# A change to a kernel

A Trainium2 kernel in Tile. Each change is traced through the code before it is run; then its result is given, and at the end why.

## The inputs

From the reference program:

~~~python
D_MODEL = 1024
BATCH = 1
SEQ = 512
DEPTH = 2
MEM_LEN = 256
HEAD_DIM = D_MODEL // 16
N_RET_HEADS = 8
N_ATT_HEADS = 8
RET_WIDTH = N_RET_HEADS * HEAD_DIM
ATT_WIDTH = N_ATT_HEADS * HEAD_DIM
MIX_WIDTH = RET_WIDTH + ATT_WIDTH
IN_WIDTH = 4 * RET_WIDTH + 3 * ATT_WIDTH
RET_CHUNK = 128
DILATED_PATTERNS = ((128, 1), (512, 4), (2048, 16))
ATT_BLOCK = 64
N_MEM_HEADS = 4
MEM_HEAD_DIM = D_MODEL // N_MEM_HEADS
PEER_HEADS = 8
PEER_N_KEYS = 128
PEER_N_EXPERTS = PEER_N_KEYS * PEER_N_KEYS
PEER_TOPK = 16
PEER_QUERY_DIM = 256
PEER_HALF = PEER_QUERY_DIM // 2
PEER_TOKEN_BLOCK = 128
RMS_EPS = 1e-6
NEG_INF = -1e30
kernel_name = 'hybrid_retention_dilated_peer_encoder'
_drawn_inputs = setup_inputs
def setup_inputs(seed: int = 0) -> dict:
    key = jax.random.key(seed)
    ks = jax.random.split(key, 20)
    f32 = jnp.float32
    def normal(k, shape, scale):
        return jax.random.normal(k, shape, f32) * scale
    def gain(k, shape):
        return 1.0 + 0.05 * jax.random.normal(k, shape, f32)
    base_logit = jnp.log(2.0 ** (5.0 + jnp.arange(N_RET_HEADS, dtype=f32)) - 1.0)
    return {
        'x': normal(ks[0], (BATCH, SEQ, D_MODEL), 1.0),
        'mem': normal(ks[1], (BATCH, MEM_LEN, D_MODEL), 1.0),
        'norm_mix': gain(ks[2], (DEPTH, D_MODEL)),
        'w_in': normal(ks[3], (DEPTH, D_MODEL, IN_WIDTH), D_MODEL ** -0.5),
        'ret_decay_logit': base_logit[None, None, :] + 0.1 * jax.random.normal(ks[4], (DEPTH, 2, N_RET_HEADS), f32),
        'ret_norm_gain': gain(ks[5], (DEPTH, RET_WIDTH)),
        'att_norm_gain': gain(ks[6], (DEPTH, ATT_WIDTH)),
        'w_out': normal(ks[7], (DEPTH, MIX_WIDTH, D_MODEL), MIX_WIDTH ** -0.5),
        'norm_mem': gain(ks[8], (DEPTH, D_MODEL)),
        'norm_mem_kv': gain(ks[9], (DEPTH, D_MODEL)),
        'w_mem_q': normal(ks[10], (DEPTH, D_MODEL, D_MODEL), D_MODEL ** -0.5),
        'w_mem_kv': normal(ks[11], (DEPTH, D_MODEL, 2 * D_MODEL), D_MODEL ** -0.5),
        'w_mem_o': normal(ks[12], (DEPTH, D_MODEL, D_MODEL), D_MODEL ** -0.5),
        'norm_ffn': gain(ks[13], (DEPTH, D_MODEL)),
        'peer_w_query': normal(ks[14], (DEPTH, D_MODEL, PEER_HEADS * PEER_QUERY_DIM), D_MODEL ** -0.5),
        'peer_sub_keys': normal(ks[15], (DEPTH, 2, PEER_N_KEYS, PEER_HALF), PEER_HALF ** -0.5),
        'peer_expert_down': normal(ks[16], (DEPTH, PEER_N_EXPERTS, D_MODEL), D_MODEL ** -0.5),
        'peer_expert_up': normal(ks[17], (DEPTH, PEER_N_EXPERTS, D_MODEL), (PEER_HEADS * PEER_TOPK) ** -0.5),
        'norm_final': gain(ks[18], (D_MODEL,)),
    }
def setup_inputs(seed=0):
    import zlib
    import numpy as np
    out = dict(_drawn_inputs(seed))
    spreads = {}
    factors = {'norm_mem': 8.0, 'norm_mem_kv': 5.764, 'norm_ffn': 4.888}
    for name, (base, spread) in spreads.items():
        noise = np.random.default_rng([zlib.crc32(name.encode()), seed]).standard_normal(out[name].shape)
        drawn = base * np.exp(spread * noise) if base else spread * noise
        out[name] = __import__('jax').numpy.asarray(drawn.astype(out[name].dtype))
    for name, factor in factors.items():
        out[name] = (out[name] * factor).astype(out[name].dtype)
    return out
~~~

## The kernel

This version passes the check below. Parts that the changes do not touch are left out, as marked.

~~~python
import math
from contextlib import ExitStack
import concourse.bass as bass
import concourse.tile as tile
from concourse import mybir
from concourse._compat import with_exitstack
F32 = mybir.dt.float32
F32R = mybir.dt.float32r
BF = mybir.dt.bfloat16
F16 = mybir.dt.float16
I32 = mybir.dt.int32
U32 = mybir.dt.uint32
U16 = mybir.dt.uint16
AF = mybir.ActivationFunctionType
OP = mybir.AluOpType
AX = mybir.AxisListType.X
PSUM = bass.MemoryType.PSUM
DRAM = bass.MemoryType.DRAM
D = 1024
S = 512
L = 2
NB = 4
KT = 8
MEM = 256
NK = 128
NE = NK * NK
SLOTS = 128
HD = 64
EPS = 1e-6
WREL = 896
SIZES = [16, 8, 5, 4, 3, 2, 2, 2]
NCAND = 50
GSC = 4096.0
ND = 384
TB = 16
OB = 8
GI = 8
QB = 3
CB = 10
LAG = 24
EMIT = (2,)
TCK = {"schedule_with_timeline_sim": True}
RB = 3
CA = 3
A4 = 3
B2 = 3
WR = 4
KH = 7
AH = 5
NOW = 1
FP = ((0, 1, 0), (1, 1, 1))
GA = 1
GSTEP = 2
SIDE = 262
class Kernel:
    def __init__(self, ctx, tc, a, out):
        self.ctx, self.tc, self.nc, self.a, self.out = ctx, tc, tc.nc, a, out
    def pool(self, st, name, bufs=1, space=None, side=None):
        kw = {"reuse_waits": "tile"} if space is None else {"space": space}
        if side:
            kw["side"] = side
        return st.enter_context(self.tc.tile_pool(name=name, bufs=bufs, **kw))
    def bcast_rows(self, dst, src, offset, n):
        ap = bass.AP(tensor=src.tensor, offset=src.offset + offset, ap=[[0, 128], [1, n]])
        self.nc.sync.dma_start(dst, ap)
    def rstd(self, pool, ss, n, width):
        nc = self.nc
        v = pool.tile([128, width], F32, name="rs_v", bufs=2)
        nc.vector.tensor_scalar(v, ss, 1.0 / n, EPS, op0=OP.mult, op1=OP.add)
        yi = pool.tile([128, width], I32, name="rs_y", bufs=2)
# ... lines 71 to 73 left out
        b = pool.tile([128, width], F32, name="rs_b", bufs=2)
        for _ in range(3):
# ... lines 76 to 79 left out
    def norm_rows(self, pool, xs, gain, keep=None, tag=("nr_h", 2)):
        nc = self.nc
        for i, x in enumerate(xs):
            h = (keep or {}).get(i)
            if h is None:
                h = pool.tile([128, D], F32, name=tag[0], bufs=tag[1])
            ss = pool.tile([128, 1], F32, name="nr_ss", bufs=2)
            nc.scalar.activation(h, x, AF.Square, accum_out=ss)
            r = self.rstd(pool, ss, D, 1)
            nc.vector.scalar_tensor_tensor(h, x, r, gain, op0=OP.mult, op1=OP.mult)
            yield i, h
    def split(self, hi, lo, src):
        self.nc.scalar.activation(hi, src, AF.Copy)
        self.nc.vector.tensor_sub(lo, src, hi)
    def to_T(self, h, out, col, out2=None, col2=0):
        nc = self.nc
        for g in range(2):
            pt = self.ps.tile([128, 4, 128], F32, name="t", bufs=2)
            for k in range(4):
                kk = 4 * g + k
                nc.tensor.transpose(pt[:, k, :], h[:, kk * 128:(kk + 1) * 128], self.ident)
            self.parts(out, (slice(4 * g, 4 * g + 4), slice(col, col + 128)), pt)
            if out2:
                self.parts(out2, (slice(4 * g, 4 * g + 4), slice(col2, col2 + 128)), pt)
    def parts(self, out, at, src):
        o = [t[:, at[0], at[1]] for t in out]
        if len(o) == 2:
            self.split(*o, src)
        else:
            self.nc.scalar.activation(o[0], src, AF.Copy)
    def wload(self, src):
        raw = self.wp.tile([128, D], F32, name="w_raw", bufs=WR)
        self.nc.sync.dma_start(raw if len(src.shape) == 2 else raw.rearrange("p (a b) -> p a b", a=src.shape[1]), src)
        return raw
    def wsplit(self, src, pool=None):
        raw = self.wload(src)
        hi = (pool or self.wp).tile([128, D], F32R, name="w_hi", bufs=2 if pool else 3)
        lo = (pool or self.wp).tile([128, D], F32R, name="w_lo", bufs=2 if pool else 3)
        self.split(hi, lo, raw)
        return hi, lo
    def weights(self, w, c0, full):
        for g in range(2):
            src = w[g * 512:(g + 1) * 512, c0:c0 + 256].rearrange("(k p) c -> p k c", p=128)
            parts = (self.wload(src),) if full else self.wsplit(src)
            yield [t.rearrange("p (k c) -> p k c", k=4) for t in parts]
    def proj_T(self, *args):
        for _ in self.proj_T_steps(*args):
            pass
    def proj_N(self, *args):
        for _ in self.proj_N_steps(*args):
            pass
    def proj_T_steps(self, w, c0, ncols, hT, T, evac):
        nc = self.nc
        pairs = ((0, 0), (0, 1), (1, 0)) if len(hT) == 2 else ((0, 0),)
        for u in range(ncols // 256):
            wt = list(self.weights(w, c0 + u * 256, len(hT) == 1))
            for s in range(2):
                ps = self.ps.tile([128, 512], F32, name="pj", bufs=2)
# ... lines 138 to 143 left out
    def proj_N_steps(self, w, c0, ncols, hT, blocks, evac):
        nc = self.nc
        pairs = ((0, 0), (0, 1), (1, 0)) if len(hT) == 2 else ((0, 0),)
        for u in range(ncols // 256):
            wt = list(self.weights(w, c0 + u * 256, len(hT) == 1))
            for i in range(blocks):
                ps = self.ps.tile([128, 512], F32, name="pj", bufs=2)
# ... lines 151 to 157 left out
    def setup(self):
# ... lines 159 to 162 left out
        self.ps = self.pool(self.ctx, "psum", space=PSUM)
        self.ident = c.tile([128, 128], F32, name="ident")
        self.iota_r = c.tile([128, NK, OB], F16, name="iota_r")
        self.iota_c = c.tile([128, NCAND, 16], F16, name="iota_c")
        with ExitStack() as st:
            t = self.pool(st, "setup", side="right")
            jp = t.tile([128, 128], I32, name="jp", bufs=2)
            nc.gpsimd.iota(jp, pattern=[[1, 128]], base=0, channel_multiplier=-1)
            nc.vector.tensor_scalar(self.ident, jp, 0.0, None, op0=OP.is_equal)
            jp = t.tile([128, 128], I32, name="jp", bufs=2)
            nc.gpsimd.iota(jp, pattern=[[1, 128]], base=0, channel_multiplier=0)
            iota = t.tile([128, 128], F32, name="iota")
# ... lines 175 to 178 left out
        for b in range(NB):
            t = self.xpool.tile([128, D], F32, name=f"x{b}")
            nc.sync.dma_start(t, a["x"][0, b * 128:(b + 1) * 128, :])
            self.x.append(t)
    def log_gamma(self, pool, l):
        nc = self.nc
        z = pool.tile([128, 16], F32, name="lg_z")
        self.bcast_rows(z, self.a["ret_decay_logit"], l * 16, 16)
        n = pool.tile([128, 16], F32, name="lg_n")
        nc.vector.tensor_scalar(n, z, -1.0, None, op0=OP.mult)
        nc.vector.tensor_tensor(n, z, n, op=OP.min)
        e = pool.tile([128, 16], F32, name="lg_e")
        nc.scalar.activation(e, n, AF.Exp)
        s = pool.tile([128, 16], F32, name="lg_s")
# ... lines 193 to 195 left out
        s2 = pool.tile([128, 16], F32, name="lg_s2")
        nc.vector.tensor_mul(s2, s, s)
        p = pool.tile([128, 16], F32, name="lg_p")
# ... lines 199 to 203 left out
        lg = pool.tile([128, 16], F32, name="lg")
        nc.vector.scalar_tensor_tensor(lg, z, 0.0, p, op0=OP.min, op1=OP.add)
        return lg
    def q_stack(self, sb, p, scale):
        nc = self.nc
        q = sb.tile([128, 2, S], F32R, name="Q", bufs=QB)
        lo = sb.tile([128, S], F32R, name="qlo", bufs=2)
        for j in range(2):
            r = slice(64 * j, 64 * j + 64)
            nc.scalar.activation(q[r, j, :], p[r, :], AF.Copy, scale=scale)
            nc.vector.scalar_tensor_tensor(lo[r, :], p[r, :], scale, q[r, j, :], op0=OP.mult, op1=OP.subtract)
            o = slice(64 - 64 * j, 128 - 64 * j)
            nc.scalar.dma_start(q[o, j, :].bitcast(F32), lo[r, :].bitcast(F32))
        return q
    def k_stack(self, sb, p, scale):
        nc = self.nc
        hi = sb.tile([128, 2, S], F32R, name="K1", bufs=QB)
        lo = sb.tile([128, 2, S], F32R, name="K2", bufs=QB)
        for j in range(2):
            r = slice(64 * j, 64 * j + 64)
            o = slice(64 - 64 * j, 128 - 64 * j)
            nc.scalar.activation(hi[r, j, :], p[r, :], AF.Copy, scale=scale)
            nc.scalar.dma_start(hi[o, j, :].bitcast(F32), hi[r, j, :].bitcast(F32))
            nc.vector.scalar_tensor_tensor(lo[r, j, :], p[r, :], scale, hi[r, j, :], op0=OP.mult, op1=OP.subtract)
            nc.scalar.dma_start(lo[o, j, :].bitcast(F32), lo[r, j, :].bitcast(F32))
        return hi, lo
    def heads(self, sb, w, cq, ck, hT, sq, sk):
        for u in range(2):
            qs, ks = [], []
            self.proj_T(w, cq + u * 256, 256, hT, S, lambda ct, p: qs.append(self.q_stack(sb, p, sq)))
            self.proj_T(w, ck + u * 256, 256, hT, S, lambda ct, p: ks.append(self.k_stack(sb, p, sk)))
            for c in range(2):
                for j in range(2):
                    yield 4 * u + 2 * c + j, qs[c][:, j, :], [k[:, j, :] for k in ks[c]]
    def norm_heads(self, sb, cat, gain, g, silu=None):
# ... lines 239 to 241 left out
        sq = sb.tile([128, NB, 256], F32, name="nr_h", bufs=2)
        nc.scalar.activation(sq, v, AF.Square)
        ss = sb.tile([128, 16], F32, name="hss", bufs=2)
# ... lines 245 to 251 left out
    def mix(self, l, kvp):
        nc, a, ps = self.nc, self.a, self.ps
        with ExitStack() as st:
# ... lines 255 to 258 left out
            relp = ea.tile([128, WREL], F16, name="relp")
            nc.sync.dma_start(relp, a["relpos"])
            reln = ea.tile([128, WREL], F16, name="reln")
            nc.sync.dma_start(reln, a["relneg"])
            gain = sb.tile([128, D], F32, name="gain")
            self.bcast_rows(gain, a["norm_mix"], l * D, D)
            hT = (sb.tile([128, KT, S], F32R, name="T_hi"), sb.tile([128, KT, S], F32R, name="T_lo"))
# ... lines 266 to 268 left out
            def N_out(c0, silu=False):
                t = ea.tile([128, NB, 512], F32, name="rv", bufs=2)
                def evac(i, c, p):
                    o = t[:, i, c:c + 256]
                    if silu:
                        nc.scalar.activation(o, p, AF.Exp, scale=-1.0)
                        nc.vector.tensor_scalar(o, o, 1.0, None, op0=OP.add)
                        nc.vector.reciprocal(o, o)
                        nc.vector.tensor_mul(o, p, o)
                    else:
                        nc.scalar.activation(o, p, AF.Copy)
# ... lines 280 to 282 left out
            cat = sb.tile([128, NB, D], F32, name="cat")
            for h, q, ks in self.heads(ea, w, 0, 512, hT, 1.0, HD ** -0.5):
                dm = ea.tile([128, WREL], F32, name="dm", bufs=2)
# ... lines 286 to 289 left out
                for kb in range(NB):
                    s = ps.tile([128, 512], F32, name="s", bufs=2)
                    for i in range(2):
                        nc.tensor.matmul(s, ks[i][:, kb * 128:(kb + 1) * 128], q, start=(i == 0), stop=(i == 1))
                    pt = ea.tile([128, 512], F32, name="pt", bufs=5)
# ... lines 295 to 297 left out
                po = ps.tile([128, NB, HD], F32, name="og"[h % 2])
# ... lines 299 to 303 left out
            gcat = sb.tile([128, D], F32, name="gain")
# ... lines 305 to 310 left out
            den = sb.tile([128, 8, NB], F32, name="den")
            rden = sb.tile([128, 8, NB], F32, name="rden")
            for h, q, ks in self.heads(ea, w, 2048, 2560, hT, HD ** -0.5, 1.0):
                if h == KH:
                    kT = self.mem_norm(l, sb)
                bias = ea.tile([128, WREL], F32, name="dm", bufs=2)
                nc.sync.dma_start(bias, a["att_bias"][h])
                po = ps.tile([128, NB, HD], F32, name="og"[h % 2])
                for qb in range(NB):
                    s = ps.tile([128, 512], F32, name="s", bufs=2)
                    for i in range(2):
                        nc.tensor.matmul(s, q[:, qb * 128:(qb + 1) * 128], ks[i], start=(i == 0), stop=(i == 1))
                    p = ea.tile([128, 512], F32, name="p", bufs=3)
                    m = ea.tile([128, 2], F32, name="m", bufs=4)
# ... lines 325 to 328 left out
                    tp = ps.tile([128, 4, 128], F32, name="t", bufs=2)
                    for kb in range(NB):
                        nc.tensor.transpose(tp[:, kb, :], p[:, kb * 128:(kb + 1) * 128], self.ident)
                    pt = ea.tile([128, 4, 128], F32, name="pt", bufs=5)
# ... lines 333 to 349 left out
            cT = (cp.tile([128, KT, S], F32R, name="C_hi"), cp.tile([128, KT, S], F32R, name="C_lo"))
            for k in range(KT):
                pt = ps.tile([128, NB, 128], F32, name="t", bufs=2)
# ... lines 353 to 355 left out
            def ev_x(i, c, p):
                nc.vector.tensor_add(self.x[i][:, c:c + 256], p, self.x[i][:, c:c + 256])
# ... lines 358 to 361 left out
    def mem_norm(self, l, sb):
        nc, a = self.nc, self.a
        kT = sb.tile([128, KT, S], F32R, name="T_hi")
        kT = (kT[:, :, :MEM], kT[:, :, MEM:])
        t = sb.tile([128, 4, D], F32, name="T_lo")
        self.bcast_rows(t[:, 3, :], a["norm_mem_kv"], l * D, D)
        for i in range(2):
            x = t[:, i, :]
            nc.sync.dma_start(x, a["mem"][0, i * 128:(i + 1) * 128, :])
            ss = sb.tile([128, 1], F32, name="nr_ss", bufs=2)
# ... lines 372 to 376 left out
    def mem_kv(self, l, lp, hT):
        nc, a = self.nc, self.a
        self.mk = lp.tile([128, KT, MEM], F32, name="mk")
        self.mv = lp.tile([128, 2, D], F32, name="mv")
        def ev_k(ct, p):
            nc.scalar.activation(self.mk[:, ct, :], p, AF.Copy, scale=256 ** -0.5)
        self.proj_T(a["w_mem_kv"][l], 0, D, hT, MEM, ev_k)
        yield
        def ev_v(i, c, p):
            nc.scalar.activation(self.mv[:, i, c:c + 256], p, AF.Copy)
        self.proj_N(a["w_mem_kv"][l], D, D, hT, 2, ev_v)
    def tail(self, l, pair, sb, gp, lp):
        nc, a, ps = self.nc, self.a, self.ps
        xs = self.x[2 * pair:2 * pair + 2]
        gain = sb.tile([128, D], F32, name="a4", bufs=A4)
        self.bcast_rows(gain, a["norm_mem"], l * D, D)
        def operand(full, name):
            if full:
                return sb.tile([128, KT, 256], F32, name=name),
            return sb.tile([128, KT, 256], F32R, name="P_hi"), sb.tile([128, KT, 256], F32R, name="P_lo")
        hT = operand(FP[pair][0], "P_lo")
# ... lines 398 to 400 left out
        qT = gp.tile([128, KT, 256], F32, name="mq", bufs=2)
        def ev_q(ct, p):
            nc.scalar.activation(qT[:, ct, :], p, AF.Copy)
        yield from self.proj_T_steps(a["w_mem_q"][l], 0, D, hT, 256, ev_q)
        oT = operand(FP[pair][1], "P_hi")
        for hh in range(2):
            pT = sb.tile([128, 2, 2, 256], F32, name="a4", bufs=A4)
            for b in range(2):
                s = ps.tile([128, 2, 256], F32, name="s", bufs=2)
# ... lines 410 to 414 left out
                m = sb.tile([128, 8], F32, name="mm", bufs=4)
                nc.vector.reduce_max(m[:, 0:2], s, axis=AX)
                nc.vector.tensor_scalar(m[:, 2:4], m[:, 0:2], -1.0, None, op0=OP.mult)
                p = sb.tile([128, 2, 256], F32, name="b2", bufs=B2)
# ... lines 419 to 424 left out
                tp = ps.tile([128, 4, 128], F32, name="t", bufs=2)
# ... lines 426 to 429 left out
            for j in range(2):
                hd = 2 * hh + j
                po = ps.tile([128, 2, 256], F32, name="o", bufs=1)
# ... lines 433 to 439 left out
        def ev_x(i, c, p):
            nc.vector.tensor_add(xs[i][:, c:c + 256], p, xs[i][:, c:c + 256])
        yield from self.proj_N_steps(a["w_mem_o"][l], 0, D, oT, 2, ev_x)
        gain = sb.tile([128, D], F32, name="a4", bufs=A4)
        self.bcast_rows(gain, a["norm_ffn"], l * D, D)
        d = 2 * pair * 128
        inner = d + 256 <= ND
        hT = [t[:, :, d:d + 256] for t in self.hT] if inner else operand(FP[pair][2], "P_lo")
        keep = {}
        for i in range(2):
            b = 2 * pair + i
            if b * 128 >= ND:
                keep[i] = self.hn[b] = lp.tile([128, D], F32, name=f"hn{b}")
        for i, h in self.norm_rows(sb, xs, gain, keep, ("a4", A4)):
            b = 2 * pair + i
            self.to_T(h, hT, i * 128, self.hT if b * 128 < ND and not inner else None, b * 128)
        yield
        R = [Route(self, l, 2 * pair + i, gp, lp) for i in range(2)]
        self.routes += R
        q2 = {}
        def ev_p(ct, p):
            hd, c = divmod(ct, 2)
            if c == 0:
                q2[0] = sb.tile([128, 2, 256], F32, name="b2", bufs=B2)
# ... lines 464 to 466 left out
            for i in range(2):
                sc = ps.tile([128, 2, 128], F32, name="s", bufs=2)
# ... lines 469 to 471 left out
                wk = sb.tile([128, 2, 128], F32, name="b2", bufs=B2)
# ... lines 473 to 475 left out
    def top16(self, v, idx, src, wk):
        nc = self.nc
        nc.vector.max(v[:, 0:8], src)
        nc.vector.max_index(idx[:, 0:8], v[:, 0:8], src)
        nc.vector.match_replace(wk, v[:, 0:8], src, -3e38)
        nc.vector.max(v[:, 8:16], wk)
        nc.vector.max_index(idx[:, 8:16], v[:, 8:16], wk)
    def sparse(self, b, r, gp, lp):
        nc, a = self.nc, self.a
        ei = r.ei
        act = lp.tile([128, SLOTS], F32, name=f"act{b}")
        c = lp.tile([128, SLOTS], F32, name=f"cf{b}")
        def gather(tab, j):
            t = gp.tile([128, D], F32, name="row", bufs=RB)
            nc.gpsimd.indirect_dma_start(out=t, out_offset=None, in_=tab,
                                         in_offset=bass.IndirectOffsetOnAxis(ap=ei[:, j:j + 1], axis=0))
            return t
        for j in range(SLOTS):
            t = gather(a["expert_down"], j)
            nc.vector.scalar_tensor_tensor(t, t, 1.0, self.hn[b], op0=OP.mult, op1=OP.mult, accum_out=act[:, j:j + 1])
            yield
        nc.scalar.activation(c, act, AF.Gelu_apprx_tanh)
        nc.vector.tensor_mul(c, c, r.g)
        for j in range(SLOTS):
            t = gather(a["expert_up"], j)
            nc.vector.scalar_tensor_tensor(self.x[b], t, c[:, j:j + 1], self.x[b], op0=OP.mult, op1=OP.add)
            yield
    def dense(self, l, sb, ap, gates, late_pool, side):
        nc, a, ps = self.nc, self.a, self.ps
        nb = ND // 128
        banks = ["s", "s", "t", "t", "o", "g", "pj", "pj"]
        acc = [[ps.tile([128, 512], F32, name=banks[2 * b + h], bufs=banks.count(banks[2 * b + h])) for h in range(2)]
               for b in range(2)]
        spare = banks[2 * nb:]
        hi, lo = self.hT
        gview = self.Gd.rearrange("n p i t -> p n i t")
        started = set()
        def load_gates(pool, i1, b0, b1, name, bufs):
            n = 128 // TB
            gt = pool.tile([128, (b1 - b0) * n, GI, TB], F32, name=name, bufs=bufs)
            nc.sync.dma_start(gt, gview[:, b0 * n:b1 * n, i1:i1 + GI, :])
            return gt
        def down(i1):
            dh, dl = (t.rearrange("p (k e) -> p k e", k=KT) for t in self.wsplit(a["down_T"][l, i1]))
            bank = spare[i1 % len(spare)]
            pa = ps.tile([128, 512], F32, name=bank, bufs=banks.count(bank))
            for k in range(KT):
                nc.tensor.matmul(pa[:, :ND], dh[:, k, :], hi[:, k, :], start=(k == 0), stop=False)
                nc.tensor.matmul(pa[:, :ND], dh[:, k, :], lo[:, k, :], start=False, stop=False)
                nc.tensor.matmul(pa[:, :ND], dl[:, k, :], hi[:, k, :], start=False, stop=(k == KT - 1))
            return pa
        def gelu(pool, pa, b0, b1, name, bufs):
            c = pool.tile([128, (b1 - b0) * 128], F32, name=name, bufs=bufs)
            nc.scalar.activation(c, pa[:, b0 * 128:b1 * 128], AF.Gelu_apprx_tanh)
            return c
        def gated(c, gt, i1):
            nc.vector.tensor_mul(c.rearrange("p (n t) -> p n t", t=TB), c.rearrange("p (n t) -> p n t", t=TB),
                                 gt[:, :, i1 % GI, :])
            ch = sb.tile([128, ND], F32R, name="ch", bufs=2)
            cl = sb.tile([128, ND], F32R, name="cl", bufs=2)
            n = c.shape[1]
            self.split(ch[:, :n], cl[:, :n], c)
            return ch, cl
        def up_table(i1):
            return self.wsplit(a["expert_up"][l * NE + i1 * NK:l * NE + (i1 + 1) * NK, :], pool=sb)
        def up(cc, uu, b0, b1, last):
            for b in range(b0, b1):
                s = slice((b - b0) * 128, (b - b0 + 1) * 128)
                for x, y in ((0, 0), (0, 1), (1, 0)):
                    for h in range(2):
                        nc.tensor.matmul(acc[b][h], cc[x][:, s], uu[y][:, h * 512:(h + 1) * 512],
                                         start=(b, h) not in started, stop=last and x == 1)
                        started.add((b, h))
        late, owed = {}, 0.0
        for i1 in range(LAG):
            if i1 % GI == 0:
                ga = load_gates(sb, i1, 0, NOW, "gta", GA)
            pa = down(i1)
            c = gelu(ap, pa, 0, NOW, "ca", CA)
            late[i1] = gelu(ap if i1 < AH else sb, pa, NOW, nb, "cb", AH if i1 < AH else LAG - AH)
            uu = up_table(i1)
            up(gated(c, ga, i1), uu, 0, NOW, False)
            take(gates, GSTEP)
        take(gates, 1000)
        lt, rest = late_pool()
        side = side(lt)
        acc.append([ps.tile([128, 512], F32, name=banks[2 * nb - 2 + h], bufs=banks.count(banks[2 * nb - 2 + h]))
                    for h in range(2)])
        gt = None
        for i1 in range(LAG, NK):
            if i1 % GI == 0:
                gt = load_gates(lt, i1, 0, nb, "gt", 2)
            pa = down(i1)
            c = gelu(lt, pa, 0, nb, "c", 3)
            uu = up_table(i1)
            up(gated(c, gt, i1), uu, 0, nb, i1 == NK - 1)
            n = i1 - LAG - 4
            if 0 <= n < LAG:
                if n % GI == 0:
                    gb = load_gates(lt, n, NOW, nb, "gtb", 1)
                uu = up_table(n)
                up(gated(late[n], gb, n), uu, NOW, nb, False)
            owed += SIDE / (NK - LAG)
            take(side, int(owed))
            owed -= int(owed)
        take(side, 1000)
        for b in range(nb):
            xb = self.x[b]
            for h in range(2):
                nc.vector.tensor_add(xb[:, h * 512:(h + 1) * 512], acc[b][h], xb[:, h * 512:(h + 1) * 512])
    def layer(self, l):
        nc, a = self.nc, self.a
        with ExitStack() as lst:
            st = lst.enter_context(ExitStack())
            self.mix(l, st)
            lp = self.pool(lst, "layer", side="right")
            dp = self.pool(lst, "gdram", space=DRAM)
            self.hn, self.routes = {}, []
            self.Gd = dp.tile([ND // TB, 128, NK, TB], F32, name="Gd")
            self.hT = (lp.tile([128, KT, ND], F32R, name="hT_hi"), lp.tile([128, KT, ND], F32R, name="hT_lo"))
            self.keysT = lp.tile([128, 2, NK], F32, name="keysT")
            nc.sync.dma_start(self.keysT, a["keys_T"][l].rearrange("c d k -> d c k"))
            ap = self.pool(lst, "ahead", side="right")
            gst = lst.enter_context(ExitStack())
            gp = self.pool(gst, "gates", side="right")
            with st:
                sb = self.pool(st, "tail")
                t0, t1 = (self.tail(l, pair, sb, gp, lp) for pair in range(2))
                for t, n in ((t0, 11), (t1, 1), (t0, 1), (t1, 4), (t0, 1000)):
                    take(t, n)
                side = chain(*[r.choose() for r in self.routes[:NOW]])
                for n, _ in enumerate(t1):
                    take(side, EMIT[n] if n < len(EMIT) else EMIT[-1])
                take(side, 1000)
            gates = chain(*[r.choose() for r in self.routes[NOW:] if r.b * 128 < ND])
            def late_pool():
                gst.close()
                return self.pool(lst, "dense2"), 0
            def sparse(sb):
                for r in self.routes:
                    if r.b * 128 >= ND:
                        r.sb = sb
                        yield from r.half(0)
                        yield from r.half(1)
                        r.rows(lp)
                        yield from self.sparse(r.b, r, sb, lp)
            self.dense(l, self.pool(lst, "dense"), ap, gates, late_pool, sparse)
    def final(self):
        nc, a = self.nc, self.a
        with ExitStack() as st:
            sb = self.pool(st, "fin")
            gain = sb.tile([128, D], F32, name="gain")
            self.bcast_rows(gain, a["norm_final"], 0, D)
            for b, h in self.norm_rows(sb, self.x, gain):
                nc.sync.dma_start(self.out[0, b * 128:(b + 1) * 128, :], h)
class Route:
    def __init__(self, k, l, b, sb, lp):
        self.k, self.l, self.b, self.sb = k, l, b, sb
        i = b % 2
        if b * 128 >= ND:
            i, sb = b, lp
        self.sv = sb.tile([128, 8, 2, 16], F32, name=f"sv{i}")
        self.si = sb.tile([128, 8, 2, 16], U32, name=f"si{i}")
        self.ef = sb.tile([128, SLOTS], F32, name=f"ef{i}")
        self.g = lp.tile([128, SLOTS], F32, name=f"g{b}")
    def half(self, hf):
        nc, sb = self.k.nc, self.sb
        hs = slice(4 * hf, 4 * hf + 4)
        sv, si = self.sv[:, hs], self.si[:, hs]
        sif = sb.tile([128, 4, 2, 16], F32, name="sif", bufs=2)
        nc.vector.tensor_copy(sif, si)
        cand = sb.tile([128, 4, NCAND], F32, name="cand")
        cande = sb.tile([128, 4, NCAND], F32, name="cande")
        o = 0
        for r, n in enumerate(SIZES):
            nc.vector.tensor_add(cand[:, :, o:o + n], sv[:, :, 0, r:r + 1].to_broadcast([128, 4, n]), sv[:, :, 1, 0:n])
            nc.vector.scalar_tensor_tensor(cande[:, :, o:o + n], sif[:, :, 0, r:r + 1].to_broadcast([128, 4, n]),
                                           float(NK), sif[:, :, 1, 0:n], op0=OP.mult, op1=OP.add)
            o += n
        nc.vector.tensor_add(cand[:, :, o:o + 8], sv[:, :, 0, 8:16], sv[:, :, 1, 0:1].to_broadcast([128, 4, 8]))
        nc.vector.scalar_tensor_tensor(cande[:, :, o:o + 8], sif[:, :, 0, 8:16], float(NK),
                                       sif[:, :, 1, 0:1].to_broadcast([128, 4, 8]), op0=OP.mult, op1=OP.add)
        best = sb.tile([128, 4, 16], F32, name="best", bufs=2)
        pos = sb.tile([128, 4, 16], U32, name="pos", bufs=2)
        for h in range(4):
            wk = sb.tile([128, NCAND], F32, name="wkc")
            self.k.top16(best[:, h, :], pos[:, h, :], cand[:, h, :], wk)
        posf = sb.tile([128, 4, 16], F16, name="posf", bufs=2)
        nc.vector.tensor_copy(posf, pos)
        for h in range(0, 4, 2):
            wide = sb.tile([128, 2, NCAND, 16], U16, name="wide")
            nc.scalar.activation(wide, cande[:, h:h + 2, :, None].to_broadcast([128, 2, NCAND, 16]), AF.Copy)
            pick = sb.tile([128, 2, NCAND, 16], U16, name="pick")
            nc.vector.tensor_tensor(pick, self.k.iota_c[:, None].to_broadcast([128, 2, NCAND, 16]),
                                    posf[:, h:h + 2, None, :].to_broadcast([128, 2, NCAND, 16]), op=OP.is_equal)
            nc.vector.tensor_mul(pick, pick, wide)
            n = NCAND
            while n > 2:
                m = n // 2
                nc.vector.tensor_add(pick[:, :, 0:m], pick[:, :, 0:m], pick[:, :, n - m:n])
                n -= m
            yield
            o = (4 * hf + h) * 16
            nc.vector.tensor_add(self.ef[:, o:o + 32].rearrange("p (h j) -> p h j", j=16), pick[:, :, 0], pick[:, :, 1])
        gd = sb.tile([128, 4, 16], F32, name="gd", bufs=2)
        nc.vector.tensor_sub(gd, best, best[:, :, 0:1].to_broadcast([128, 4, 16]))
        nc.scalar.activation(gd, gd, AF.Exp)
        gs = sb.tile([128, 4], F32, name="gs", bufs=2)
        nc.vector.reduce_sum(gs, gd, axis=AX)
        nc.vector.reciprocal(gs, gs)
        nc.vector.tensor_mul(self.g[:, hf * 64:hf * 64 + 64].rearrange("p (h k) -> p h k", k=16), gd,
                             gs[:, :, None].to_broadcast([128, 4, 16]))
    def choose(self):
        yield from self.half(0)
        yield from self.half(1)
        yield from self.gates()
    def rows(self, lp):
        self.ei = lp.tile([128, SLOTS], I32, name=f"ei{self.b}")
        self.k.nc.vector.tensor_scalar(self.ei, self.ef, float(self.l * NE), None, op0=OP.add)
    def gates(self):
        k, nc, sb, ps = self.k, self.k.nc, self.sb, self.k.ps
        tp = ps.tile([128, 4, 128], F32, name="o", bufs=1)
        nc.tensor.transpose(tp[:, 0, :], self.ef, k.ident)
        nc.tensor.transpose(tp[:, 1, :], self.g, k.ident)
        ei = sb.tile([128, SLOTS], I32, name="gi_e")
        nc.vector.tensor_copy(ei, tp[:, 0, :])
        ii = sb.tile([128, 3, SLOTS], I32, name="gi_i")
# ... lines 703 to 705 left out
        iT = sb.tile([128, 3, 128], F16, name="gi_T")
        nc.vector.tensor_copy(iT, ii)
        gg = sb.tile([128, 2, 128], F16, name="gi_g")
        nc.scalar.activation(gg[:, 0, :], tp[:, 1, :], AF.Copy, scale=GSC)
        nc.vector.scalar_tensor_tensor(gg[:, 1, :], tp[:, 1, :], GSC, gg[:, 0, :], op0=OP.mult, op1=OP.subtract)
        def same(j, n, name):
            t = sb.tile([128, n, 128], F16, name=name)
            v = [128, n, 128 // OB, OB]
            nc.vector.tensor_tensor(t.rearrange("p n (a b) -> p n a b", b=OB),
                                    k.iota_r[:, 0:n, None, :].to_broadcast(v),
                                    iT[:, j, None, :].rearrange("p n (a b) -> p n a b", b=OB).to_broadcast(v),
                                    op=OP.is_equal)
            return t
        low, high = same(1, 16, "gi_v"), [None, same(2, 8, "gi_u")]
        high[0] = sb.tile([128, 8, 128], F16, name="gi_w")
# ... lines 721 to 723 left out
        for tb in range(128 // TB):
            stage = sb.tile([128, NK, TB], F32, name="mq", bufs=2)
            for ob in range(TB // OB):
                ts = slice(tb * TB + ob * OB, tb * TB + ob * OB + OB)
                oh = [sb.tile([128, NK, OB], F16, name=f"oh{j}", bufs=2) for j in range(3)]
# ... lines 729 to 734 left out
                for q in range(OB // 4):
                    pg = ps.tile([128, 4, 128], F32, name="go"[q % 2], bufs=1)
# ... lines 737 to 744 left out
            yield
def take(it, n):
    for _ in range(n):
        if next(it, it) is it:
            return
def chain(*its):
    for it in its:
        yield from it
@with_exitstack
def peer_encoder(ctx, tc, a, out):
    k = Kernel(ctx, tc, a, out)
    k.setup()
    for l in range(L):
        k.layer(l)
    k.final()
def _constants(np):
    p = np.arange(128)[:, None]
    rel = np.arange(WREL)[None, :] - 384 - p
    d = np.abs(rel)
    count = (d <= 64).astype(np.float64)
    count += (d % 4 == 0) & (d <= 256)
    count += (d % 16 == 0)
    logc = np.where(count > 0, np.log(np.maximum(count, 1.0)), -1e30)
    slopes = 2.0 ** -(np.arange(8) + 1.0)
    bias = np.where(count[None] > 0, logc[None] - slopes[:, None, None] * d[None], -1e30)
    return {"relpos": np.maximum(rel, 0).astype(np.float16), "relneg": np.maximum(-rel, 0).astype(np.float16),
            "att_bias": bias.astype(np.float32)}
def _arrays(np, inputs):
    t = {k: np.ascontiguousarray(v) for k, v in inputs.items()}
    down, up, keys = t.pop("peer_expert_down"), t.pop("peer_expert_up"), t.pop("peer_sub_keys")
    t["keys_T"] = np.ascontiguousarray(keys.transpose(0, 1, 3, 2))
    t["expert_down"] = down.reshape(L * NE, D)
    t["expert_up"] = up.reshape(L * NE, D)
    t["down_T"] = np.ascontiguousarray(down.reshape(L, NK, NK, KT, 128).transpose(0, 1, 4, 3, 2))
    t.update(_constants(np))
    return t
def kernel(**inputs):
# ... lines 782 to 786 left out
    aps = {k: nc.dram_tensor(f"in_{k}", v.shape, mybir.dt.from_np(v.dtype), kind="ExternalInput").ap()
           for k, v in arrays.items()}
    out = nc.dram_tensor("out_0", (1, S, D), F32, kind="ExternalOutput").ap()
# ... lines 790 to 794 left out
~~~

## The check

Each version is built for the chip and then run in the instruction-level simulator with its race detector on. The run must end, and the outputs must be finite and agree with the reference within bounds. A version can fail by a data race, a semaphore race, a deadlock, NaN or inf, wrong values, a read of memory that it has not written, or a refusal by the build. The simulator fills memory that was never written with NaN and refuses most reads of bytes that still belong to an earlier tile. Tile gives a tile its slot at its first write; tiles of one tag take their slots in the order in which the code first writes them, while other ready work may be reordered; a deadlock over slots is found when the kernel is built.

## Change 1, to the kernel above

~~~diff
--- before.py
+++ after.py
@@ -37,11 +37,14 @@
 GI = 8
 QB = 3
 CB = 10
-LAG = 24
+LAG = 16
 EMIT = (2,)
 TCK = {"schedule_with_timeline_sim": True}
 RB = 3
-CA = 3
+CA = 6
+ORDER = "0" * 11 + "10" + "1111" + "0" * 8 + "1" * 7
+DP = (2,) * 8
+BANKS = ("s", "s"), ("t", "t"), ("o", "g")
 A4 = 3
 B2 = 3
 WR = 4
@@ -385,8 +388,9 @@
         def ev_v(i, c, p):
             nc.scalar.activation(self.mv[:, i, c:c + 256], p, AF.Copy)
         self.proj_N(a["w_mem_kv"][l], D, D, hT, 2, ev_v)
-    def tail(self, l, pair, sb, gp, lp):
+    def tail(self, l, pair, pools, gp, lp):
         nc, a, ps = self.nc, self.a, self.ps
+        sb = pools["tail"]
         xs = self.x[2 * pair:2 * pair + 2]
         gain = sb.tile([128, D], F32, name="a4", bufs=A4)
         self.bcast_rows(gain, a["norm_mem"], l * D, D)
@@ -444,7 +448,10 @@
         self.bcast_rows(gain, a["norm_ffn"], l * D, D)
         d = 2 * pair * 128
         inner = d + 256 <= ND
-        hT = [t[:, :, d:d + 256] for t in self.hT] if inner else operand(FP[pair][2], "P_lo")
+        if inner:
+            hT = [t[:, :, d:d + 256] for t in self.hT]
+        else:
+            hT = pools["hq"].tile([128, KT, 256], F32, name="hq"),
         keep = {}
         for i in range(2):
             b = 2 * pair + i
@@ -454,6 +461,7 @@
             b = 2 * pair + i
             self.to_T(h, hT, i * 128, self.hT if b * 128 < ND and not inner else None, b * 128)
         yield
+        sb = pools["tail"]
         R = [Route(self, l, 2 * pair + i, gp, lp) for i in range(2)]
         self.routes += R
         q2 = {}
@@ -500,89 +508,6 @@
             t = gather(a["expert_up"], j)
             nc.vector.scalar_tensor_tensor(self.x[b], t, c[:, j:j + 1], self.x[b], op0=OP.mult, op1=OP.add)
             yield
-    def dense(self, l, sb, ap, gates, late_pool, side):
-        nc, a, ps = self.nc, self.a, self.ps
-        nb = ND // 128
-        banks = ["s", "s", "t", "t", "o", "g", "pj", "pj"]
-        acc = [[ps.tile([128, 512], F32, name=banks[2 * b + h], bufs=banks.count(banks[2 * b + h])) for h in range(2)]
-               for b in range(2)]
-        spare = banks[2 * nb:]
-        hi, lo = self.hT
-        gview = self.Gd.rearrange("n p i t -> p n i t")
-        started = set()
-        def load_gates(pool, i1, b0, b1, name, bufs):
-            n = 128 // TB
-            gt = pool.tile([128, (b1 - b0) * n, GI, TB], F32, name=name, bufs=bufs)
-            nc.sync.dma_start(gt, gview[:, b0 * n:b1 * n, i1:i1 + GI, :])
-            return gt
-        def down(i1):
-            dh, dl = (t.rearrange("p (k e) -> p k e", k=KT) for t in self.wsplit(a["down_T"][l, i1]))
-            bank = spare[i1 % len(spare)]
-            pa = ps.tile([128, 512], F32, name=bank, bufs=banks.count(bank))
-            for k in range(KT):
-                nc.tensor.matmul(pa[:, :ND], dh[:, k, :], hi[:, k, :], start=(k == 0), stop=False)
-                nc.tensor.matmul(pa[:, :ND], dh[:, k, :], lo[:, k, :], start=False, stop=False)
-                nc.tensor.matmul(pa[:, :ND], dl[:, k, :], hi[:, k, :], start=False, stop=(k == KT - 1))
-            return pa
-        def gelu(pool, pa, b0, b1, name, bufs):
-            c = pool.tile([128, (b1 - b0) * 128], F32, name=name, bufs=bufs)
-            nc.scalar.activation(c, pa[:, b0 * 128:b1 * 128], AF.Gelu_apprx_tanh)
-            return c
-        def gated(c, gt, i1):
-            nc.vector.tensor_mul(c.rearrange("p (n t) -> p n t", t=TB), c.rearrange("p (n t) -> p n t", t=TB),
-                                 gt[:, :, i1 % GI, :])
-            ch = sb.tile([128, ND], F32R, name="ch", bufs=2)
-            cl = sb.tile([128, ND], F32R, name="cl", bufs=2)
-            n = c.shape[1]
-            self.split(ch[:, :n], cl[:, :n], c)
-            return ch, cl
-        def up_table(i1):
-            return self.wsplit(a["expert_up"][l * NE + i1 * NK:l * NE + (i1 + 1) * NK, :], pool=sb)
-        def up(cc, uu, b0, b1, last):
-            for b in range(b0, b1):
-                s = slice((b - b0) * 128, (b - b0 + 1) * 128)
-                for x, y in ((0, 0), (0, 1), (1, 0)):
-                    for h in range(2):
-                        nc.tensor.matmul(acc[b][h], cc[x][:, s], uu[y][:, h * 512:(h + 1) * 512],
-                                         start=(b, h) not in started, stop=last and x == 1)
-                        started.add((b, h))
-        late, owed = {}, 0.0
-        for i1 in range(LAG):
-            if i1 % GI == 0:
-                ga = load_gates(sb, i1, 0, NOW, "gta", GA)
-            pa = down(i1)
-            c = gelu(ap, pa, 0, NOW, "ca", CA)
-            late[i1] = gelu(ap if i1 < AH else sb, pa, NOW, nb, "cb", AH if i1 < AH else LAG - AH)
-            uu = up_table(i1)
-            up(gated(c, ga, i1), uu, 0, NOW, False)
-            take(gates, GSTEP)
-        take(gates, 1000)
-        lt, rest = late_pool()
-        side = side(lt)
-        acc.append([ps.tile([128, 512], F32, name=banks[2 * nb - 2 + h], bufs=banks.count(banks[2 * nb - 2 + h]))
-                    for h in range(2)])
-        gt = None
-        for i1 in range(LAG, NK):
-            if i1 % GI == 0:
-                gt = load_gates(lt, i1, 0, nb, "gt", 2)
-            pa = down(i1)
-            c = gelu(lt, pa, 0, nb, "c", 3)
-            uu = up_table(i1)
-            up(gated(c, gt, i1), uu, 0, nb, i1 == NK - 1)
-            n = i1 - LAG - 4
-            if 0 <= n < LAG:
-                if n % GI == 0:
-                    gb = load_gates(lt, n, NOW, nb, "gtb", 1)
-                uu = up_table(n)
-                up(gated(late[n], gb, n), uu, NOW, nb, False)
-            owed += SIDE / (NK - LAG)
-            take(side, int(owed))
-            owed -= int(owed)
-        take(side, 1000)
-        for b in range(nb):
-            xb = self.x[b]
-            for h in range(2):
-                nc.vector.tensor_add(xb[:, h * 512:(h + 1) * 512], acc[b][h], xb[:, h * 512:(h + 1) * 512])
     def layer(self, l):
         nc, a = self.nc, self.a
         with ExitStack() as lst:
@@ -595,31 +520,36 @@
             self.hT = (lp.tile([128, KT, ND], F32R, name="hT_hi"), lp.tile([128, KT, ND], F32R, name="hT_lo"))
             self.keysT = lp.tile([128, 2, NK], F32, name="keysT")
             nc.sync.dma_start(self.keysT, a["keys_T"][l].rearrange("c d k -> d c k"))
-            ap = self.pool(lst, "ahead", side="right")
             gst = lst.enter_context(ExitStack())
+            hq = self.pool(gst, "hq", side="right")
             gp = self.pool(gst, "gates", side="right")
-            with st:
-                sb = self.pool(st, "tail")
-                t0, t1 = (self.tail(l, pair, sb, gp, lp) for pair in range(2))
-                for t, n in ((t0, 11), (t1, 1), (t0, 1), (t1, 4), (t0, 1000)):
-                    take(t, n)
-                side = chain(*[r.choose() for r in self.routes[:NOW]])
-                for n, _ in enumerate(t1):
-                    take(side, EMIT[n] if n < len(EMIT) else EMIT[-1])
-                take(side, 1000)
+            pools = {"tail": self.pool(st, "tail"), "hq": hq}
+            t0, t1 = (self.tail(l, pair, pools, gp, lp) for pair in range(2))
+            for t in ORDER:
+                take((t0, t1)[int(t)], 1)
+            st.close()
+            pools["tail"] = self.pool(lst, "peer")
+            dense = Dense(self, l, self.pool(lst, "dense"))
+            side = chain(*[r.choose() for r in self.routes[:NOW]])
+            for n in range(8):
+                take(t1, 1)
+                dense.ahead(DP[n])
+                take(side, EMIT[n] if n < len(EMIT) else EMIT[-1])
+            take(t1, 1000)
+            take(side, 1000)
             gates = chain(*[r.choose() for r in self.routes[NOW:] if r.b * 128 < ND])
-            def late_pool():
-                gst.close()
-                return self.pool(lst, "dense2"), 0
-            def sparse(sb):
+            dense.first(gates)
+            gst.close()
+            late = self.pool(lst, "late")
+            def sparse():
                 for r in self.routes:
                     if r.b * 128 >= ND:
-                        r.sb = sb
+                        r.sb = late
                         yield from r.half(0)
                         yield from r.half(1)
                         r.rows(lp)
-                        yield from self.sparse(r.b, r, sb, lp)
-            self.dense(l, self.pool(lst, "dense"), ap, gates, late_pool, sparse)
+                        yield from self.sparse(r.b, r, late, lp)
+            dense.rest(late, sparse())
     def final(self):
         nc, a = self.nc, self.a
         with ExitStack() as st:
@@ -628,6 +558,92 @@
             self.bcast_rows(gain, a["norm_final"], 0, D)
             for b, h in self.norm_rows(sb, self.x, gain):
                 nc.sync.dma_start(self.out[0, b * 128:(b + 1) * 128, :], h)
+class Dense:
+    def __init__(self, k, l, sb):
+        self.k, self.l, self.sb = k, l, sb
+        self.nb = ND // 128
+        self.gview = k.Gd.rearrange("n p i t -> p n i t")
+        self.acc, self.started = {}, set()
+        self.ca, self.cb = {}, {}
+        self.n = 0
+    def bank(self, b):
+        for h in range(2):
+            self.acc[b, h] = self.k.ps.tile([128, 512], F32, name=BANKS[b][h], bufs=BANKS[b].count(BANKS[b][h]))
+    def load_gates(self, pool, i1, b0, b1, name, bufs):
+        n = 128 // TB
+        gt = pool.tile([128, (b1 - b0) * n, GI, TB], F32, name=name, bufs=bufs)
+        self.k.nc.sync.dma_start(gt, self.gview[:, b0 * n:b1 * n, i1:i1 + GI, :])
+        return gt
+    def down(self, i1):
+        k = self.k
+        dh, dl = (t.rearrange("p (k e) -> p k e", k=KT) for t in k.wsplit(k.a["down_T"][self.l, i1]))
+        hi, lo = k.hT
+        pa = k.ps.tile([128, 512], F32, name="pj", bufs=2)
+        for kk in range(KT):
+            for x, y in ((dh, hi), (dh, lo), (dl, hi)):
+                k.nc.tensor.matmul(pa[:, :ND], x[:, kk, :], y[:, kk, :], start=(kk == 0 and x is dh and y is hi),
+                                   stop=(kk == KT - 1 and x is dl))
+        return pa
+    def gelu(self, pool, pa, b0, b1, name, bufs):
+        c = pool.tile([128, (b1 - b0) * 128], F32, name=name, bufs=bufs)
+        self.k.nc.scalar.activation(c, pa[:, b0 * 128:b1 * 128], AF.Gelu_apprx_tanh)
+        return c
+    def gated(self, c, gt, i1):
+        v = c.rearrange("p (n t) -> p n t", t=TB)
+        self.k.nc.vector.tensor_mul(v, v, gt[:, :, i1 % GI, :])
+        n = c.shape[1]
+        ch = self.sb.tile([128, ND], F32R, name="ch", bufs=2)
+        cl = self.sb.tile([128, ND], F32R, name="cl", bufs=2)
+        self.k.split(ch[:, :n], cl[:, :n], c)
+        return ch, cl
+    def up(self, c, gt, i1, b0, b1, last=False):
+        k = self.k
+        r = self.l * NE + i1 * NK
+        uu = k.wsplit(k.a["expert_up"][r:r + NK, :], pool=self.sb)
+        cc = self.gated(c, gt, i1)
+        for b in range(b0, b1):
+            s = slice((b - b0) * 128, (b - b0 + 1) * 128)
+            for x, y in ((0, 0), (0, 1), (1, 0)):
+                for h in range(2):
+                    k.nc.tensor.matmul(self.acc[b, h], cc[x][:, s], uu[y][:, h * 512:(h + 1) * 512],
+                                       start=(b, h) not in self.started, stop=last and x == 1)
+                    self.started.add((b, h))
+    def ahead(self, n):
+        for i1 in range(self.n, min(self.n + n, LAG)):
+            pa = self.down(i1)
+            self.ca[i1] = self.gelu(self.sb, pa, 0, NOW, "ca", CA)
+            self.cb[i1] = self.gelu(self.sb, pa, NOW, self.nb, "cb", LAG)
+            self.n = i1 + 1
+    def first(self, gates):
+        for b in range(2):
+            self.bank(b)
+        for i1 in range(LAG):
+            if i1 % GI == 0:
+                ga = self.load_gates(self.sb, i1, 0, NOW, "gta", GA)
+            self.ahead(i1 + 1 + CA - 2 - self.n)
+            self.up(self.ca.pop(i1), ga, i1, 0, NOW)
+            take(gates, GSTEP)
+        take(gates, 1000)
+    def rest(self, sb, side):
+        k = self.k
+        self.bank(2)
+        owed = 0.0
+        for i1 in range(LAG, NK):
+            if i1 % GI == 0:
+                gt = self.load_gates(sb, i1, 0, self.nb, "gt", 2)
+            self.up(self.gelu(sb, self.down(i1), 0, self.nb, "c", 3), gt, i1, 0, self.nb, i1 == NK - 1)
+            n = i1 - LAG - 4
+            if 0 <= n < LAG:
+                if n % GI == 0:
+                    gb = self.load_gates(sb, n, NOW, self.nb, "gtb", 1)
+                self.up(self.cb.pop(n), gb, n, NOW, self.nb)
+            owed += SIDE / (NK - LAG)
+            take(side, int(owed))
+            owed -= int(owed)
+        take(side, 1000)
+        for (b, h), t in self.acc.items():
+            x = k.x[b][:, h * 512:(h + 1) * 512]
+            k.nc.vector.tensor_add(x, t, x)
 class Route:
     def __init__(self, k, l, b, sb, lp):
         self.k, self.l, self.b, self.sb = k, l, b, sb
@@ -642,7 +658,7 @@
         nc, sb = self.k.nc, self.sb
         hs = slice(4 * hf, 4 * hf + 4)
         sv, si = self.sv[:, hs], self.si[:, hs]
-        sif = sb.tile([128, 4, 2, 16], F32, name="sif", bufs=2)
+        sif = sb.tile([128, 4, 2, 16], F32, name="sif")
         nc.vector.tensor_copy(sif, si)
         cand = sb.tile([128, 4, NCAND], F32, name="cand")
         cande = sb.tile([128, 4, NCAND], F32, name="cande")
@@ -655,12 +671,12 @@
         nc.vector.tensor_add(cand[:, :, o:o + 8], sv[:, :, 0, 8:16], sv[:, :, 1, 0:1].to_broadcast([128, 4, 8]))
         nc.vector.scalar_tensor_tensor(cande[:, :, o:o + 8], sif[:, :, 0, 8:16], float(NK),
                                        sif[:, :, 1, 0:1].to_broadcast([128, 4, 8]), op0=OP.mult, op1=OP.add)
-        best = sb.tile([128, 4, 16], F32, name="best", bufs=2)
-        pos = sb.tile([128, 4, 16], U32, name="pos", bufs=2)
+        best = sb.tile([128, 4, 16], F32, name="best")
+        pos = sb.tile([128, 4, 16], U32, name="pos")
         for h in range(4):
             wk = sb.tile([128, NCAND], F32, name="wkc")
             self.k.top16(best[:, h, :], pos[:, h, :], cand[:, h, :], wk)
-        posf = sb.tile([128, 4, 16], F16, name="posf", bufs=2)
+        posf = sb.tile([128, 4, 16], F16, name="posf")
         nc.vector.tensor_copy(posf, pos)
         for h in range(0, 4, 2):
             wide = sb.tile([128, 2, NCAND, 16], U16, name="wide")
@@ -677,7 +693,7 @@
             yield
             o = (4 * hf + h) * 16
             nc.vector.tensor_add(self.ef[:, o:o + 32].rearrange("p (h j) -> p h j", j=16), pick[:, :, 0], pick[:, :, 1])
-        gd = sb.tile([128, 4, 16], F32, name="gd", bufs=2)
+        gd = sb.tile([128, 4, 16], F32, name="gd")
         nc.vector.tensor_sub(gd, best, best[:, :, 0:1].to_broadcast([128, 4, 16]))
         nc.scalar.activation(gd, gd, AF.Exp)
         gs = sb.tile([128, 4], F32, name="gs", bufs=2)
~~~

### Trace

1. The diff, hunk by hunk.
- Constants: `LAG` 24→16, `CA` 3→6, new `ORDER` (32 characters), `DP = (2,) * 8`, `BANKS` s,s / t,t / o,g.
- `tail` signature: takes `pools` and reads `sb = pools["tail"]` at its start.
- `tail`, third operand: for pair 1 (`d = 256`, 512 > `ND` = 384, not inner) `hT` is a new F32 tile `hq` [128, 8, 256] in pool `hq`.
- `tail` after the `yield`: `sb` is read again from `pools["tail"]`, so `ev_p` may allocate `b2` in pool `peer`.
- The method `dense` is removed, with pool `ahead`.
- `layer`: new pools `hq` and `peer`, `late` in place of `dense2`, `dense` opened earlier; `st.close()` after `ORDER`; eight trips interleave `take(t1, 1)`, `dense.ahead(2)` and route 0's `choose`; then `first`, `gst.close()`, `rest`.
- Class `Dense`: in pool `dense` the SBUF tags `ca` (6 slots), `cb` (16 slots), `gta` (1), `ch`, `cl`, `w_hi`, `w_lo`; PSUM tags `pj`, `s`, `t`, `o`, `g`.
- `Route.half`: `sif`, `best`, `pos`, `posf`, `gd` go from 2 slots to 1.

2. Does `ORDER` stop both generators at a safe point? It holds 11 + 1 + 8 = 20 steps of `t0` and 1 + 4 + 7 = 12 steps of `t1`. The old schedule gave `t0` 12 steps before its rest. If that twelfth step ends at the printed `yield` after `to_T`, then `t0` has 8 more steps for the 8 PEER heads, and `t1` stands at the same `yield` after its 12. That fits `self.hT` columns 256:384 being written before `down` reads them. The yields inside `proj_T_steps` and `proj_N_steps` are left out, so the counts cannot be confirmed. `t0` is never drained with a `take(t0, 1000)`; whatever follows its twentieth yield is not emitted, and those lines are left out too.

3. How many `ca` tiles does `ahead` write before `first`? The loop is `for i1 in range(self.n, min(self.n + n, LAG))`, called as `dense.ahead(DP[n])` with 2 each time.
- Trip n=0: i1 = 0, 1; `self.n` = 2.
- Trip n=2: i1 = 4, 5; `self.n` = 6. All six `ca` slots are now held.
- Trip n=3: i1 = 6, 7; `ca[6]` needs a seventh slot.
- Trip n=7: i1 = 14, 15; `self.n` = 16 = `LAG`.
Sixteen `ca` tiles are written by `self.gelu(self.sb, pa, 0, NOW, "ca", CA)` with `bufs` 6. In `first`, `self.ahead(i1 + 1 + CA - 2 - self.n)` at i1=0 is `ahead(5 - 16)`, an empty range, and at i1=15 it is `ahead(4)` capped at 16, also empty. The formula in `first` aims at a lead of at most 5 tiles, while `DP` has already built a lead of 16.

4. What frees slot 0 of `ca`? The readers of `ca[0]` are in `gated`, reached only through `self.up(self.ca.pop(i1), ga, i1, 0, NOW)` in `first`: `tensor_mul(v, v, gt[...])` and `split(ch, cl, c)`. Emission order alone does not decide, since ready work may be reordered, so the question is whether those readers depend on anything behind the `ca[6]` write.
- `gt` is `gta`, loaded by `load_gates` from `gview[:, 0:8, 0:8, :]`, which is `Gd[0:8]`, all eight stages of route 0 (`128 // TB` = 8). The store of `stage` into `Gd` is in left-out lines of `gates`, but `Gd` has no other printed writer.
- So `ca[0]` is freed only after route 0's `choose` has finished.

5. Does the stalled `ca[6]` block PSUM tag `pj`? `down` takes `pa = k.ps.tile([128, 512], F32, name="pj", bufs=2)`. `pa(6)` has two readers, the `ca[6]` and `cb[6]` activations, and is held until both run. `pa(7)` takes the other slot and is held for `ca[7]`, which is first written after `ca[6]`. Both `pj` slots are then held. The next `pj` tile in code order is in trip n=4, `take(t1, 1)`, the query projection through `proj_T_steps`, `ps = self.ps.tile([128, 512], F32, name="pj", bufs=2)`. It cannot get a slot. From there on `t1`'s `ev_p` for the remaining heads and `down(8)` to `down(15)` all stand still until `ca[0]` and `ca[1]` are freed.

6. Can route 0 finish without `t1`? `half` yields twice per call and `gates` nine times: 2 + 2 + 9 = 13 yields at 2 per trip, so trips 0 and 1 cover the halves and trips 2 to 6 emit the stages. The tiles of its stages are `stage` (`mq`, 2 slots in `gp`), `oh0..2`, and PSUM `o` and `g`. The printed lines of `ev_p` use `b2` and `s`. The earlier `mq` users (`qT` of both pairs) are finished by then. No printed shared tag ties route 0 to the stalled `pj`, so `Gd[0:8]` and `gta` can complete. The multiply on `ca[0]` and `split` into `ch`, `cl` can then run, which frees slot 0 even without the matmuls. The cycle does not close at `ca[6]`.

7. How far does that release go? `ch` and `cl` have `bufs=2`. `gated(0)` and `gated(1)` fill both slots and free `ca[0]` and `ca[1]`. `gated(2)` needs the slot of `ch(0)`, whose last readers are the matmuls into `self.acc[0, h]`. Those are `bank(0)`, tag `s` with `bufs` 2, both slots, first written after every earlier `s` tile. The earlier ones include `sc = ps.tile([128, 2, 128], F32, name="s", bufs=2)` in `ev_p` for all of `t1`'s heads, up to trip n=7.
- Freed: `ca[0]`, `ca[1]`, so `ca[6]`, `ca[7]` are written and `pa(6)`, `pa(7)` are released.
- Trip n=4: `t1`'s `pj` tiles run, then `pa(8)` and `pa(9)` take both slots.
- `ca[8]` needs the slot of one of `ca[2..7]`. The split of `ca[2]` needs a `ch` slot; `ch` tiles are first written in code order, so none of `ca[3..7]` passes it.
- `ch(0)` is freed by matmuls into `acc[0, 0]`, which needs the `sc` tiles of trips 5 to 7 first.
- Those `sc` tiles are fed by projections that need `pj`, held by `pa(8)` and `pa(9)` for `ca[8]` and `ca[9]`.
The cycle is `ca[8]` → `ch(2)` → `acc[0, h]` (`s`) → `sc` of trip 5 → `pj` → `pa(8)` → `ca[8]`. It rests on slot counts and per-tag write order, so no schedule escapes it. It assumes only that part of `t1`'s projection is still emitted after `ahead` has reached i1=9. That holds if the steps of `t1` are spread over the eight trips as step 2 suggests.

8. The remaining places.
- `cb`: 16 tiles in 16 slots, all live until `rest`, where n = i1 − 20 runs 0..15 for i1 = 20..35; the count fits.
- `acc[1, h]` first gets `start=True` at i1=16, and `acc[2, h]` likewise; the `started` set handles both.
- `sif`, `best`, `pos`, `posf`, `gd` with one slot: each is read inside the same `half` before the next `half` writes it, which only serialises.
- Space: `cb` is 16 × 1024 B = 16 KiB, `ca` 3 KiB, `hq` 8 KiB, `w_hi`/`w_lo` 16 KiB, `ch`/`cl` 6 KiB, `gta` 4 KiB. `late` now opens beside `peer` and `dense`. The weight pool, `kvp` and other pools are not added up here, so the total stays open. `LAG` shrank by 8 KiB of `cb` and pool `ahead` is gone.
- Pools `peer` and `dense` open after `st.close()`; the `hq` operand is F32 with one part, as `FP[1][2]` = 1 was before.

9. Weighing. The slot cycle of step 7 follows from `DP` summing to 16 against `CA` = 6, two `ch` slots and two `pj` slots, and holds on every schedule. A deadlock over slots is found when the kernel is built, so it would come before any simulated fault, such as an unfinished `t0` from step 2. A refusal for SBUF space is possible but cannot be shown from the printed lines, and ranks below. The forecast is a deadlock reported at build time.

Verdict before the run: it deadlocks (chance of passing: 6 in 100).

### Result

The version deadlocked.

~~~text
DeadlockException: Deadlock detected!
Tile ch_7435 (needed by I-7437, InstActivation from kernel.py::95) is waiting for a slot of tag 'ch' (without tag= or offset=, a tile's tag is its name) of pool 'dense' (bufs=2); all of that tag's slots are held by ch_7251, ch_7339.
Tile ca_6560 (needed by I-6561, InstActivation from kernel.py::589) is waiting for a slot of tag 'ca' (without tag= or offset=, a tile's tag is its name) of pool 'dense' (bufs=6); all of that tag's slots are held by ca_5921, ca_5956, ca_6123, ca_6158, ca_6329, ca_6364.
Tile w_raw_6991 (needed by I-6992, InstDMACopy from kernel.py::115) is waiting for a slot of tag 'w_raw' (without tag= or offset=, a tile's tag is its name) of pool 'wts' (bufs=4); all of that tag's slots are held by w_raw_6707, w_raw_6709, w_raw_6938, w_raw_6940.
Tile pj_6711 (needed by I-6712, InstMatmult from kernel.py::143) is waiting for a slot of tag 'pj' (without tag= or offset=, a tile's tag is its name) of pool 'psum' (bufs=2); all of that tag's slots are held by pj_6535, pj_6570.
If the tiles on a line above must be live at the same time, raise bufs= for their tag or give some of them another tag.
  line 806, in kernel: with tile.TileContext(nc, **TCK) as tc:
~~~

## Trying a fix

Step 7 of the trace found it. `ca_6560` is `ca[8]`, blocked by `ca[2..7]`; `ch_7435` is the third `ch`; `pj_6535` and `pj_6570` are `pa(8)` and `pa(9)`, blocking `pj_6711` of `t1`. `DP` must sum to at most `CA`; raising `CA` costs unproven space.

~~~diff
--- before.py
+++ after.py
@@ -44,5 +44,5 @@
 CA = 6
 ORDER = "0" * 11 + "10" + "1111" + "0" * 8 + "1" * 7
-DP = (2,) * 8
+DP = (1,) * 6 + (0,) * 2
 BANKS = ("s", "s"), ("t", "t"), ("o", "g")
 A4 = 3
~~~

Six `ca` tiles now fill exactly six slots before `first`, so every `pj` tile of `down` is released and `t1` can finish with `s`. In `first`, `ca[6]` is emitted at i1=2, after `up` has consumed `ca[0]` and `ca[1]`. No tile or pool grows. The remaining risk is a hidden fault, such as the space for `late` or the step counts of `ORDER`; the numbered tiles suggest the latter are as intended. Chance of passing: 82 in 100.

The patched version passed the check.

The run confirms that a lead of six tiles passes the check; the patched version was not run on a chip. The patch cures the fault and gives up emitting ten of the sixteen `down` calls among `t1`'s trips. "`DP` must sum to at most `CA`" is too strong: by step 7, `gated(0)` and `gated(1)` free two more slots, so a sum of 8 closes no cycle there. A sum of 8 was not run.

## Why change 1 failed

The rule is Tile's, as the message reports it: a tile waits while all `bufs` slots of its tag are held. The `w_raw` line adds a link. With a one-part F32 `hT`, `t1`'s projection reads its `w_raw` tiles directly and holds them while it stalls. The matmuls of `up` need `uu`, whose `w_raw` tile comes later. The old kernel wrote each `ca` in the trip that read it, after `t1` had ended.

On a chip. The build stops while the instructions are being ordered, so no program exists and nothing reaches a chip.

The trace in hindsight. Step 7 decided it, built on the count in step 3. It closed the cycle through tag `s` alone and missed the `w_raw` wait, which blocks the same matmuls; the message lists that wait and not the one on `s`.

Steps 2, 6 and 7 rested on left-out yields and `Gd` stores. The message bears out that part of `t1`'s projection is emitted after `down(9)`, and the held `ch` tiles fit step 6. The patched version keeps `ORDER` and adds no drain of `t0`, and it passes, which settles step 2 for the check. It also keeps every tile size, slot count and pool, so the space that step 8 left open suffices.

To carry over. When a change emits producers ahead of their consumers, sum the run-ahead counts against the tag's `bufs`. If they exceed it, follow the stalled write back to the slots, in PSUM or SBUF, that its inputs hold, and check whether the consumer needs work that waits for those slots.
